# A change to a kernel

A Trainium2 kernel in raw Bass. Each change is traced through the code before it is run; then its result is given, and at the end why.

## The inputs

From the reference program:

~~~python
D_MODEL = 2048
BATCH = 1
SEQ = 512
DEPTH = 1
DEC_BATCH = 1
DEC_SEQ = 32
PAST_LEN = 128
CHUNK = 64
LEFT_CHUNKS = 8
WINDOW = LEFT_CHUNKS * CHUNK
BAND = (LEFT_CHUNKS + 1) * CHUNK
HEAD_DIM = 128
D_A = D_MODEL // 2
N_HEADS_A = D_A // HEAD_DIM
D_M = D_MODEL // 4
N_HEADS_M = D_M // HEAD_DIM
N_MEM = 256
D_RNN = D_MODEL // 4
N_RNN_BLOCKS = 8
RNN_BLOCK = D_RNN // N_RNN_BLOCKS
CONV_B = 4
LRU_C = 8.0
D_FF = 3 * D_MODEL
CONV_F = 3
REL_CLIP = 256
EPS = 1e-6
D_MIX = D_A + D_M + D_RNN
D_IN = 3 * D_A + D_M + 2 * D_RNN
SPLITS = (D_A, 2 * D_A, 3 * D_A, 3 * D_A + D_M, 3 * D_A + D_M + D_RNN)
NEG = -1e30
kernel_name = 'hybrid_stream_chunk_encoder'
~~~

The reference program's inputs, by name, type and shape:

~~~text
x_prompt: float32 [1, 512, 2048]
x_sample: float32 [1, 32, 2048]
cache_a_k: float32 [1, 1, 128, 8, 128]
cache_a_v: float32 [1, 1, 128, 8, 128]
cache_mem_k: float32 [1, 1, 256, 4, 128]
cache_mem_v: float32 [1, 1, 256, 4, 128]
cache_b_conv: float32 [1, 1, 3, 512]
state_b_h: float32 [1, 1, 512]
cache_f_conv: float32 [1, 1, 2, 12288]
mem_prompt: float32 [1, 256, 2048]
g_attn: float32 [1, 2048]
w_in: float32 [1, 2048, 4608]
g_q_a: float32 [1, 128]
g_k_a: float32 [1, 128]
rel_table: float32 [1, 8, 513]
g_q_m: float32 [1, 128]
g_k_m: float32 [1, 128]
g_mem: float32 [1, 2048]
w_mem_kv: float32 [1, 2048, 1024]
conv_b_w: float32 [1, 4, 512]
conv_b_b: float32 [1, 512]
w_rg_a: float32 [1, 8, 64, 64]
b_rg_a: float32 [1, 512]
w_rg_i: float32 [1, 8, 64, 64]
b_rg_i: float32 [1, 512]
lru_lambda: float32 [1, 512]
w_out: float32 [1, 2048, 2048]
g_ffn: float32 [1, 2048]
w_up: float32 [1, 2048, 12288]
conv_f_w: float32 [1, 3, 12288]
conv_f_b: float32 [1, 12288]
w_down: float32 [1, 6144, 2048]
~~~

## The kernel

This version passes the check below. Parts that the changes do not touch are left out, as marked.

~~~python
from contextlib import ExitStack
import concourse.bass as bass
from concourse import mybir
ALU = mybir.AluOpType
ACT = mybir.ActivationFunctionType
F32 = mybir.dt.float32
F32R = mybir.dt.float32r
P = 128
D = 2048
KT = D // P
SEQ, DEC = 512, 32
ROWS = SEQ + DEC
HALF = ROWS // 2
BODY = SEQ - HALF
N_MEM = 256
HA, HM = 8, 4
D_A, D_M, D_RNN = HA * P, HM * P, 512
RT = D_RNN // P
PAST = 128
D_FF = 6144
FT = D_FF // P
CB, CF = 4, 3
K8 = KT // 2
PROD = 7
CHUNKS = 4
K6 = FT // CHUNKS // 2
PAIRS_D = KT // 2
# ... lines 28 to 32 left out
CHUNK = 64
REL = 256
Q_TILES = SEQ // P
# ... lines 36 to 38 left out
U_MEM = 0
U_QX = U_MEM + 2 * HM
U_HEAD = U_QX + 2 * HM
# ... lines 42 to 48 stand in the diff
                  ("g_q_m", 1), ("g_k_m", 1), ("conv_b_w", CB * RT), ("conv_b_b", RT),
                  ("b_rg_a", RT), ("b_rg_i", RT), ("lam", RT), ("h0", RT),
                  ("past_b", (CB - 1) * RT), ("conv_f_w", CF * 2 * FT), ("conv_f_b", 2 * FT),
# ... lines 52 to 55 left out
N_MEMROWS = 0
N_MEMK = 1
N_XROWS = N_MEMK + HM
# ... lines 59 to 84 left out
        for n, step in enumerate(steps):
            table[step] = PROD * c + n
    return table
def encoder(nc, xT, memT, cache_kT, cache_v, cache_mkT, cache_mv, params, rel_table, w_in,
            w_mem_kv, w_rg_a, w_rg_i, w_out, w_up, w_down,
            yT, kT_out, vT_out, mkT_out, mvT_out, b_conv_out, b_h_out, f_conv_out):
    with ExitStack() as ctx:
        def sb(name, shape, dt=F32):
            return ctx.enter_context(nc.sbuf_tensor(name, shape, dt))
        def sem(name):
            return ctx.enter_context(nc.semaphore(name))
# ... lines 96 to 101 left out
        rows = sb("rows", [P, KT, ROWS])
        x_at = here()
        xh = sb("xh", [P, KT, ROWS], F32R)
        xl = sb("xl", [P, KT, ROWS], F32R)
        raw_at = here()
        raw = sb("raw", [P, 2, 16 * P])
        wh_at = here()
        wh = sb("wh", [P, 2, 16 * P], F32R)
        wl_at = here()
# ... lines 111 to 115 left out
        mean_rows = sb("mean_rows", [P, P])
        f_last = sb("f_last", [P, 2 * FT, 4])
        overlay = nc.sbuf_base
        def place(cursor, name, shape, dt=F32):
            size = 4
            for n in shape[1:]:
                size *= n
            t = nc.alloc_sbuf_tensor_at(name, shape, dt, offset=overlay + cursor[0])
            cursor[0] += -(-size // 32) * 32
            return t
        at_a = [0]
# ... lines 127 to 129 left out
        behind_z = list(at_a)
        sq_high = place(at_a, "sq_high", [P, 2, HALF], F32R)
        sq_low = place(at_a, "sq_low", [P, 2, HALF], F32R)
        sq, sd = place(behind_z, "sq", [P, 2, HALF]), place(behind_z, "sd", [P, 2, HALF])
# ... lines 134 to 146 stand in the diff
        scale_q = place(at_a, "scale_q", [P, 2])
        lam = place(at_a, "lam", [P, 7, RT])
        row_max = place(at_a, "row_max", [P, TILES])
        row_neg = place(at_a, "row_neg", [P, TILES])
# ... lines 151 to 155 left out
        def over(name, shape, offset, dt=F32):
            return nc.alloc_sbuf_tensor_at(name, shape, dt, offset=offset)
# ... lines 158 to 189 left out
        pair1_d = over("pair1_d", [P, 4, K6 * P], rows_at)
        stage = [over("stage0", [P, 2, ROWS], rows_at + 16 * K6 * P),
                 over("stage1", [P, 2, ROWS], x_at + 5 * slot_size)]
        y_rest = over("y_rest", [P, 2, ROWS], u_at + slot_size)
# ... lines 194 to 205 stand in the diff
        means = slots[3]
        ext_dram = nc.dram_tensor("bias_by_distance", [HA, EXT], F32, kind="Internal")
# ... lines 208 to 210 left out
        raw_loaded = [sem("raw_loaded0"), sem("raw_loaded1")]
        hi_split = sem("hi_split")
        lo_split = sem("lo_split")
        tile_ready = sem("tile_ready")
        tile_read = sem("tile_read")
        xhi = sem("xhi")
        xlo = sem("xlo")
        rows_used = sem("rows_used")
        params_in = sem("params_in")
        conv_f_in = sem("conv_f_in")
        mem_in = [sem(f"mem_in{n}") for n in range(4)]
        x_in = [sem(f"x_in{n}") for n in range(4)]
# ... lines 223 to 231 left out
        gates_in = sem("gates_in")
        consts = sem("consts")
        set_apart = sem("set_apart")
# ... lines 235 to 241 stand in the diff
        lam_exp = sem("lam_exp")
        squares = sem("squares")
        squares_low = sem("squares_low")
        means_ready = sem("means_ready")
# ... lines 246 to 317 left out
        def col(name, n=0):
            if isinstance(n, int):
                return par[:, PAR[name] + n:PAR[name] + n + 1]
            return par[:, bass.ds(n + PAR[name], 1)]
        def halves(ap):
            return ap.rearrange("p (c n) -> p c n", c=2)
        def k_major(w):
            return w.rearrange("(k p) n -> p k n", p=P)
# ... lines 326 to 335 left out
        def mem_bank(t):
            return slots[t % 2][:, t // 2 % 2, 0:N_MEM]
        def mem_vT(n):
            return vT[:, n % 2 * N_MEM:(n % 2 + 1) * N_MEM]
# ... lines 340 to 347 stand in the diff
            if g < FT:
                return quarter[g % 2][:, q, :]
# ... lines 350 to 356 left out
        def tiles_of(d):
            p = d % PAIRS_D
            first = p if p < 4 else p + 4
            return first, first + 4
        def two_tiles(d):
            first, second = tiles_of(d)
# ... lines 363 to 376 left out
        class Chain:
            def __init__(self, engine, semaphore):
                self.engine, self.semaphore, self.n, self.more = engine, semaphore, 0, 0
            def link(self, instruction):
                self.n += 1
                instruction.then_inc(self.semaphore, 1)
                self.engine.wait_ge(self.semaphore, self.n + self.more)
            def enter(self, i, per):
                self.at, self.per, self.more = self.n, per, per * i
            def leave(self, rounds):
                assert self.n - self.at == self.per, (self.n - self.at, self.per)
                self.n, self.more = self.n + self.per * (rounds - 1), 0
        block = ctx.enter_context(nc.Block())
# ... lines 390 to 403 stand in the diff
                n = keys.shape[1] // P
                sp.dma_start(past[:, a % 2, 0:n, :].rearrange("p c n -> p (c n)"),
                             keys).then_inc(past_in[a % 2], 16)
# ... lines 407 to 413 stand in the diff
                          cache_mv.rearrange("(c p) h d -> h p c d", p=P)[m])
            def head_loads(h, hr, flips=0, logits=0):
# ... lines 416 to 433 left out
            def store_k(h, hr, more=0):
                sp.wait_ge(normed, N_HEAD + 2 * h + 2 + 2 * more)
                apart(sp, more)
                store(kT_out, hr, kT[:, :], k_out)
            def store_v(h, hr, more=0):
                sp.wait_ge(tile_read, U_HEAD + PER_H * (h + 1) + PER_H * more)
                apart(sp, more)
# ... lines 441 to 466 stand in the diff
                    half = slice(CHUNK * b, CHUNK * (b + 1))
                    sp.dma_start(rg[half, g, :, half],
                                 w.rearrange("(t b) i j -> b i t j", b=2)[b]).then_inc(gates_in, 16)
            sp.dma_start(par[:, n_early:], params[:, n_early:]).then_inc(conv_f_in, 16)
            def store_mem_k(n):
                sp.wait_ge(normed, N_MEMK + n + 1)
                sp.dma_start(mkT_out[n], memk[:, n, :]).then_inc(mk_out, 16)
            def store_mem_v(n):
                sp.wait_ge(tile_read, HM + n + 1)
# ... lines 476 to 519 left out
            load(U_OUT, out_w(0))
            load(U_OUT + 1, out_w(1))
            load(U_OUT + 2, out_w(2))
            sp.wait_ge(mixed, RT)
# ... lines 524 to 531 stand in the diff
            def spill(k):
                sp.wait_ge(tile_read, U_OUT + k + 1)
                if k >= 4:
                    sp.wait_ge(spilled[k % 4], 16 * (k // 4))
                sp.dma_start(k_major(yT)[:, k, :], rows[:, k, :]).then_inc(spilled[k % 4], 16)
            def load_quarter(i, q):
                first = i * P + q // 2 * D_FF
                sp.dma_start(quarter[i % 2][:, q, :].rearrange("p (k n) -> p k n", k=K8),
                             k_major(w_up)[:, q % 2 * K8:(q % 2 + 1) * K8, first:first + P]
                             ).then_inc(quarter_in[i % 2][q], 16)
# ... lines 542 to 552 stand in the diff
                spill(k)
            sp.wait_ge(t_lo, 4)
# ... lines 555 to 600 left out
            for g in range(CELLS - 1):
                first = PROD * ((g - FT + PAIRS_D) // PAIRS_D)
# ... lines 603 to 677 left out
        def _(pool):
            chain = Chain(pool, pool_step)
            nc.gpsimd.memset(mean_rows[:], 1.0 / D).then_inc(consts, 1)
            nc.gpsimd.memset(z[:, 0, 0:P], 1.0 / P).then_inc(consts, 1)
            nc.gpsimd.memset(eps[:], EPS).then_inc(consts, 1)
            nc.gpsimd.memset(zero[:], 0.0).then_inc(consts, 1)
            chain.link(nc.gpsimd.memset(ident[:], 0.0))
# ... lines 685 to 722 stand in the diff
                nc.gpsimd.memset(bias[0:CHUNK, h % 2, SEQ - CHUNK:SEQ], MASKED).then_inc(bias_masked, 1)
            mask(0)
# ... lines 725 to 727 left out
            mask(HA - 1)
            pool.wait_ge(flip_read, flips_before(HM + HA))
# ... lines 730 to 736 stand in the diff
                tile = rows[:, k, :]
                if k:
# ... lines 739 to 742 left out
                if k:
                    nc.gpsimd.tensor_tensor(sum1[:], sum1[:], sq1[:], ALU.add).then_inc(sums_x1, 1)
# ... lines 745 to 776 left out
            def add_to_y(i):
# ... lines 778 to 787 left out
                nc.gpsimd.dma_start(two_tiles(d), stage[d % 2][:], accum_op=ALU.add).then_inc(y_out[d % 2], 16)
# ... lines 789 to 797 left out
                    make_t(FT - 1)
            add_to_y(CELLS - 2)
# ... lines 800 to 810 stand in the diff
                    ready(k)
                    src, dst = rows[:, k, first:end], xh[:, k, first:end]
                    if gain is None:
                        nc.scalar.copy(dst, src).then_inc(xhi, 1)
                    else:
                        nc.scalar.mul(dst, src, col(gain, k)).then_inc(xhi, 1)
                    if between and k == at:
                        between()
            def square(n, u, more=0, tiles=0, width=ROWS):
                act.wait_ge(tile_read, u + 1 + tiles)
                act.wait_ge(means_ready, n + more)
                src, dst = (z[:], sq_high[:]) if width == ROWS else \
                    (z[:, 0, 0:width], sq[:, 0, 0:width])
                nc.scalar.activation(dst, src, ACT.Square).then_inc(squares, 1)
            def root(n, more=0, width=ROWS, out=sd):
                act.wait_ge(means_ready, n + 1 + more)
                if n > 0:
                    act.wait_ge(normed, n + more)
                if width == ROWS:
                    dst, src = out[:], means[:, :, 0:HALF]
                else:
                    dst, src = out[:, 0, 0:width], means[:, 0, 0:width]
                nc.scalar.activation(dst, src, ACT.Sqrt, bias=eps[:]).then_inc(roots_ready, 1)
            def exps(a, t, more=0):
                act.wait_ge(logits_ready, TILES * a + t + 1 + TILES * more)
                n, w = (P if t < Q_TILES else DEC), keys(a, t)
                nc.scalar.activation(prob[t][0:n, 0:w], prob[t][0:n, 0:w], ACT.Exp,
                                     bias=row_neg[0:n, t:t + 1],
                                     accum_out=row_sum[0:n, t:t + 1]).then_inc(exps_ready, 1)
            def read_prob(a, t, more=0):
# ... lines 841 to 843 left out
                if t < Q_TILES:
                    n = keys(a, t)
                    nc.scalar.copy(probT[:, at:at + n], flip[:, 0:n]).then_inc(flip_read, 1)
                elif a < HM:
                    nc.scalar.copy(probT[:, at:at + 2 * DEC], flip[:, 0:2 * DEC]).then_inc(flip_read, 1)
                else:
                    chain.link(nc.scalar.copy(probT[:, at:at + DEC], flip[:, 0:DEC]))
                    nc.scalar.copy(probT[0:DEC, at + DEC:at + 2 * DEC],
                                   flip[0:DEC, DEC:2 * DEC]).then_inc(flip_read, 1)
            def read_v(h, s, more=0):
# ... lines 854 to 857 left out
                else:
                    nc.scalar.copy(v_rows[0:DEC, Q_TILES, :], flip[0:DEC, 0:P]).then_inc(flip_read, 1)
# ... lines 860 to 885 left out
            def recurrence(j, beat, last=False):
                if (beat == 2) != last:
                    return
                if beat == 0:
# ... lines 890 to 894 left out
                    nc.scalar.activation(xc[:, SEQ:ROWS], xb[:, at:at + DEC], ACT.Identity,
                                         bias=b, scale=w).then_inc(b_tap, 1)
                if beat in (2, 3):
                    n = beat - 2
                    act.wait_ge(gate_ready, 2 * j + n + 1)
                    nc.scalar.activation(halves((ga, gi)[n]), means[:, :, 0:HALF], ACT.Sigmoid,
                                         bias=col(("b_rg_a", "b_rg_i")[n], j)).then_inc(gate_open, 1)
# ... lines 902 to 907 left out
                if beat == 5:
                    act.wait_ge(ratio_ready, j + 1)
                    nc.scalar.activation(tan, tan, ACT.Sqrt, bias=zero[:]).then_inc(scale_ready, 1)
            def head_norm(beat, h, q_or_k, i=0):
# ... lines 912 to 914 left out
                else:
                    root(n, 4 * i)
            chain = Chain(act, act_step)
            act.wait_ge(consts, 6)
# ... lines 919 to 961 stand in the diff
                if m >= 1:
                    hi(u + 1)
# ... lines 964 to 1017 left out
            def gelu_gate(j):
                act.wait_ge(tile_read, U_GB + j + 1)
# ... lines 1020 to 1024 left out
                if beat in (7, 11):
                    gelu_gate(beat // 4 - 1)
            hi(U_OUT)
# ... lines 1028 to 1034 stand in the diff
                    gelu_gate(3)
                if k >= HA + HM:
                    act.wait_ge(mixed, k - HA - HM + 1)
            split_rows(None, 0, ROWS, o_ready, 11, lambda: hi(U_OUT + 1))
            def hi_x1(k):
                f, n = form_of(k)
                act.wait_ge(tile_read, U_OUT + k + 1)
                if f:
                    nc.scalar.mul(bh[:, 2, n, :], rows[:, k, HALF:ROWS], col("g_ffn", k)).then_inc(b22_hi, 1)
# ... lines 1044 to 1047 left out
                nc.scalar.mul(bh[:, f, n, :], rows[:, k, 0:HALF], col("g_ffn", k)).then_inc(x1_hi, 1)
            def scale_x1(k):
# ... lines 1050 to 1052 left out
                nc.scalar.mul(rows[:, k, :], rows[:, k, :], col("g_ffn", k)).then_inc(x1_scaled, 1)
            def hi_t(dst, src):
                nc.scalar.copy(dst, src).then_inc(t_hi, 1)
            def hi_op(p, i):
                n = at(p, i)
                if n < 2:
                    act.wait_ge(tile_ready, U_END - 1)
                elif n == 2:
                    act.wait_ge(rows_used, X1_UPPER)
# ... lines 1062 to 1074 left out
            def keep_a(i):
# ... lines 1076 to 1078 left out
                if i == 0:
                    act.wait_ge(tile_ready, U_END)
# ... lines 1081 to 1219 left out
        @block.vector
        def _(dve):
# ... lines 1222 to 1230 stand in the diff
                for k in tiles:
                    dve.wait_ge(xhi, count + k + 1)
                    src, high, dst = (t[:, k, first:end] for t in (rows, xh, xl))
                    if gain is None:
                        ins = nc.vector.tensor_tensor(dst, src, high.bitcast(F32), ALU.subtract)
                    else:
                        ins = nc.vector.scalar_tensor_tensor(dst, src, col(gain, k), high.bitcast(F32),
                                                             ALU.mult, ALU.subtract)
                    ins.then_inc(xlo, 1)
                    if between and k == at:
                        between()
# ... lines 1242 to 1245 left out
            def read_z(u, n, more=0, norms=0, width=ROWS):
                dve.wait_ge(normed, n + norms)
                dve.wait_ge(tile_ready, u + 1 + more)
# ... lines 1249 to 1252 left out
                nc.vector.tensor_tensor(dst, src, r, ALU.mult).then_inc(tile_read, 1)
            def read_v(u, v, more=0, more_v=0, width=ROWS):
# ... lines 1255 to 1265 left out
                dve.wait_ge(tile_ready, u + 1 + more)
# ... lines 1267 to 1270 left out
                nc.vector.tensor_tensor(dst, src, r, ALU.mult).then_inc(tile_read, 1)
# ... lines 1272 to 1280 left out
            def square_low(u, count, more=0, norms=0):
                dve.wait_ge(tile_read, u + 1 + more)
# ... lines 1283 to 1322 left out
            def recurrence(j, beat):
                def tap(k):
                    return col("conv_b_w", k * RT + j)
                if beat == 0:
# ... lines 1327 to 1334 left out
                    nc.vector.tensor_tensor(xb[:, at:at + DEC], src[:, 1, BODY:HALF],
                                            rstd[:, 1, BODY:HALF], ALU.mult).then_inc(tile_read, 1)
                    dve.wait_ge(tile_read, u + 1)
# ... lines 1338 to 1342 left out
                if beat == 1:
                    dve.wait_ge(b_tap, j + 1)
                    dve.wait_ge(xb_ready, j + 1)
                    for k in range(CB - 2, -1, -1):
# ... lines 1347 to 1349 left out
                        ins = nc.vector.scalar_tensor_tensor(xc[:, SEQ:ROWS], xb[:, at:at + DEC],
# ... lines 1351 to 1353 left out
                    ins.then_inc(conv_ready, 1)
# ... lines 1355 to 1372 left out
            dve.wait_ge(consts, 6)
# ... lines 1374 to 1377 left out
            link(v.tensor_scalar(L[2], raw_lam, -1.0, None, ALU.mult))
            link(v.tensor_tensor(L[0], L[2], raw_lam, ALU.max))
            v.tensor_scalar(L[2], L[2], 0.0, None, ALU.max)
# ... lines 1381 to 1389 stand in the diff
            link(v.tensor_tensor(L[4], L[1], L[3], ALU.mult))
            link(v.tensor_tensor(L[5], L[4], L[4], ALU.mult))
            link(v.tensor_scalar(L[3], L[5], 1.0 / 15, 1.0 / 13, ALU.mult, ALU.add))
# ... lines 1393 to 1399 left out
            dve.wait_ge(table_in, 16)
            flat = Q_TILES * P - 1 - REL
# ... lines 1402 to 1424 stand in the diff
                    for beat in range(4):
                        recurrence(m - 1, beat)
                        if beat == 0:
                            lo(u + 1)
# ... lines 1429 to 1473 left out
            def read_g(j):
                if j == 0:
                    dve.wait_ge(normed, N_X1ROWS)
                dve.wait_ge(tile_ready, U_GB + j + 1)
                v.tensor_tensor(z[:], psum(U_GB + j), rstd[:], ALU.mult
                                ).then_inc(tile_read, 1)
# ... lines 1480 to 1494 left out
            lo(U_OUT)
            read_g(2)
            mix_g(2)
# ... lines 1498 to 1505 stand in the diff
                if isinstance(mm, int):
                    x = halves(rows[:, mm, :])
                else:
                    x = rows[:, bass.ds(mm, 1), :].rearrange("p o (c n) -> p (o c) n", c=2)
                v.tensor_tensor(x, psum(t), x, ALU.add).then_inc(tile_read, 1)
# ... lines 1511 to 1787 left out
        def _(pe):
            mm = nc.tensor.matmul
            def products(out, weights, high, low, first, last):
                w_high, w_low = weights
                for c, (dst, hs, ls) in enumerate(zip(out, high, low)):
                    mm(dst, w_high, hs, start=first, stop=False)
                    mm(dst, w_high, ls, start=False, stop=False)
# ... lines 1795 to 1813 stand in the diff
                        pe.wait_ge(xlo, first + k + 1)
                    ins = products(out, [x[:, k, :] for x in w], [xh[:, k, a:b] for a, b in n],
                                   [xl[:, k, a:b] for a, b in n], k == 0, k == KT - 1)
                    if k == KT // 2 - 1 and stage_ends:
                        ins.then_inc(rows_used, 1)
                    if k == KT - 1:
                        ins.then_inc(tile_ready, 1)
                    if k % 4 == 3:
                        between(k // 4)
            def mean(n, matrix, square, more=0, width=ROWS):
                if n > 0:
                    pe.wait_ge(roots_ready, n + more)
                if width < ROWS:
                    mm(means[:, 0, 0:width], matrix, square[:, 0:width],
                       start=True, stop=True).then_inc(means_ready, 1)
                    return
                for c in range(2):
                    ins = mm(means[:, c, 0:HALF], matrix, square[:, c * HALF:(c + 1) * HALF],
                             start=True, stop=True)
                ins.then_inc(means_ready, 1)
# ... lines 1834 to 1838 left out
            def head_mean(n, count, more=0):
                pe.wait_ge(squares_low, count + more)
                pe.wait_ge(roots_ready, n + more)
                for c in range(2):
                    mm(means[:, c, 0:HALF], mean_head[:], sq_high[:, c, :], start=True, stop=False)
                    ins = mm(means[:, c, 0:HALF], mean_head[:], sq_low[:, c, :], start=False, stop=True)
                ins.then_inc(means_ready, 1)
            def score(a, t, more=0):
# ... lines 1847 to 1856 left out
                if t < Q_TILES:
                    key = memk[:, a, :] if a < HM else kT[:, 0:keys(a, t)]
                    ins = mm(scores[:, 0:keys(a, t)], q[:, t * P:(t + 1) * P], key, start=True, stop=True)
                elif a < HM:
                    ins = mm(scores[0:DEC, 0:N_MEM], q[:, SEQ:ROWS], cached, start=True, stop=True)
                else:
                    mm(scores[0:DEC, 0:PAST], q[:, SEQ:ROWS], cached[:, 0:PAST], start=True, stop=True)
                    ins = mm(scores[0:DEC, PAST:PAST + DEC], q[:, SEQ:ROWS], kT[:, SEQ:ROWS],
# ... lines 1865 to 1872 left out
            def flip_prob(a, t, more=0):
# ... lines 1874 to 1884 left out
                ins.then_inc(flip_ready, 1)
            def flip_memory(m):
                pe.wait_ge(tile_read, HM + m + 1)
                flip_free(m)
                for c in range(2):
                    ins = turn(flip[:, c * P:(c + 1) * P], mem_vT(m)[:, c * P:(c + 1) * P])
                ins.then_inc(flip_ready, 1)
            def flip_v(h, s, more=0):
                pe.wait_ge(tile_read, U_HEAD + PER_H * (h + 1) + PER_H * more)
                flip_free(flips_before(HM + h) + s, PER_A * more)
                if s == 0:
                    for t in range(Q_TILES):
                        ins = turn(flip[:, t * P:(t + 1) * P], vT[:, t * P:(t + 1) * P])
                else:
                    ins = turn(flip[0:DEC, 0:P], vT[:, SEQ:ROWS])
                ins.then_inc(flip_ready, 1)
            def output(a, s, more=0):
                flip_free(flips_before(a + 1) - 2 + s, PER_A * more)
                if s == 0:
                    for t in range(Q_TILES):
                        n = keys(a, t) // P
                        for c in range(n):
                            value = memv[:, a, c, :] if a < HM else v_rows[:, c, :]
                            at = probT_at(a, t) + c * P
                            ins = mm(flip[:, t * P:(t + 1) * P], value, probT[:, at:at + P],
                                     start=c == 0, stop=c == n - 1)
                else:
                    at = probT_at(a, Q_TILES)
                    mm(flip[:, 0:DEC], past[:, a % 2, 2, :], probT[:, at:at + DEC], start=True, stop=False)
                    if a < HM:
                        ins = mm(flip[:, 0:DEC], past[:, a % 2, 3, :], probT[:, at + DEC:at + 2 * DEC],
                                 start=False, stop=True)
                    else:
                        ins = mm(flip[:, 0:DEC], v_rows[0:DEC, Q_TILES, :],
                                 probT[0:DEC, at + DEC:at + 2 * DEC], start=False, stop=True)
                ins.then_inc(flip_ready, 1)
# ... lines 1921 to 1927 left out
            def band_head(h, beat, i=0):
# ... lines 1929 to 1933 left out
                if 3 <= beat < 3 + TILES:
                    flip_prob(a, beat - 3, more)
# ... lines 1936 to 1941 stand in the diff
                    pe.wait_ge(gate_open, 2 * j + n)
                for c in range(2):
                    ins = mm(means[:, c, 0:HALF], rg[:, n, j, :], xc[:, c * HALF:(c + 1) * HALF],
                             start=True, stop=True)
                ins.then_inc(gate_ready, 1)
            pe.wait_ge(consts, 6)
            def mem_between(u):
# ... lines 1949 to 1955 stand in the diff
                        if what == "k":
                            mem_mean(m)
                        else:
# ... lines 1959 to 1967 stand in the diff
                    if m == 0:
# ... lines 1969 to 1976 stand in the diff
                    memory_head(m - 1, beat)
                    if beat in (2, 3):
                        gate(m - 1, beat - 2)
                def x_b_between(beat, m=m):
                    if beat == (1 if m else 2):
                        if m:
                            pe.wait_ge(gate_open, 2 * m)
# ... lines 1984 to 1990 stand in the diff
                    b = 4 * n + beat
                    if h == 0:
                        if b == 0:
                            output(HM - 2, 1)
                        if b < 8:
                            memory_head(HM - 1, b)
                        if b == 8:
                            output(HM - 1, 1)
                        if b in (2, 3):
                            gate(HM - 1, b - 2)
                    if b in (5, 9):
                        if h == 0:
                            pe.wait_ge(gate_open, 2 * RT)
                        qk = b // 4 - 1
                        head_mean(N_HEAD + 2 * h + qk, HM + 2 * h + qk + 1, 4 * i)
                    if h >= 1:
                        band_head(h - 1, b, i)
# ... lines 2008 to 2014 left out
                        head_unit(h, n, i)
            for j in range(RT):
# ... lines 2017 to 2023 stand in the diff
                if i == 0:
                    ready, count = {1: (x1_lo, K8), 2: (x1_lo, KT), 5: (t_lo, 1), 6: (t_lo, 3),
                                    7: (t_lo, 4), 4: (t_lo, 5), 3: (b22_lo, 1)}[p]
                    pe.wait_ge(ready, count)
# ... lines 2028 to 2031 left out
                if p in (1, 2) and i == 0:
                    pe.wait_ge(tile_read, U_END - 2 + p)
# ... lines 2034 to 2044 left out
                tiles = width(i) // P
                for k in range(tiles):
# ... lines 2047 to 2049 left out
                    ins = mm(out, w_low, high[:, k, :], start=False, stop=k == tiles - 1, skip_group_check=True)
                ins.then_inc(product, 1)
# ... lines 2052 to 2085 left out
    parts = [tiles(a["g_attn"][0]), tiles(a["g_mem"][0]), tiles(a["g_ffn"][0]),
             tiles(a["g_q_a"][0]), tiles(a["g_k_a"][0]), tiles(a["g_q_m"][0]), tiles(a["g_k_m"][0]),
             tiles(a["conv_b_w"][0]), tiles(a["conv_b_b"][0]), tiles(a["b_rg_a"][0]),
             tiles(a["b_rg_i"][0]), tiles(a["lru_lambda"][0]), tiles(a["state_b_h"][0, 0]),
             past(a["cache_b_conv"][0, 0]), tiles(a["conv_f_w"][0]), tiles(a["conv_f_b"][0]),
             past(a["cache_f_conv"][0, 0])]
# ... lines 2092 to 2128 left out
~~~

## The check

Each version is built for the chip and then run in the instruction-level simulator with its race detector on. The run must end, and the outputs must be finite and agree with the reference within bounds. A version can fail by a data race, a semaphore race, a deadlock, NaN or inf, wrong values, a read of memory that it has not written, or a refusal by the build. The simulator fills memory that was never written with NaN and refuses most reads of bytes that still belong to an earlier tile.

## Change 1, to the kernel above

~~~diff
--- before.py
+++ after.py
@@ -42,7 +42,7 @@
 U_GB = U_HEAD + 3 * HA
 U_OUT = U_GB + RT
 U_END = U_OUT + KT
-X1_UPPER = 3
+X1_UPPER = 2
 PAR = {}
 _n = 0
 for _name, _w in (("g_attn", KT), ("g_mem", KT), ("g_ffn", KT), ("g_q_a", 1), ("g_k_a", 1),
@@ -134,13 +134,15 @@
         vT = place(at_a, "vT", [P, ROWS])
         memk = place(at_a, "memk", [P, HM, N_MEM])
         memv = place(at_a, "memv", [P, HM, 2, P])
+        probT = place(at_a, "probT", [P, 10 * P + 2 * DEC])
+        mem_x_at = overlay + at_a[0]
         qT = place(at_a, "qT", [P, ROWS])
         kT = place(at_a, "kT", [P, ROWS])
         v_rows = place(at_a, "v_rows", [P, TILES, P])
         prob = [place(at_a, f"prob{t}", [P, max(t + 1, 2) * P]) for t in range(Q_TILES)]
         prob.append(place(at_a, "prob_s", [P, N_MEM]))
-        probT = place(at_a, "probT", [P, 10 * P + 2 * DEC])
         bias = place(at_a, "bias", [P, 2, SEQ])
+        assert overlay + at_a[0] >= mem_x_at + 4 * KT * N_MEM
         past = place(at_a, "past", [P, 2, 4, P])
         rg = place(at_a, "rg", [P, 2, RT, P])
         xb = place(at_a, "xb", [P, ROWS + 2 * (CB - 1)])
@@ -194,12 +196,14 @@
         assert u_at + slot_size + 8 * ROWS <= rows_at + KT * ROWS * 4 and 5 * slot_size + 8 * ROWS <= 8 * form
         xc, ga, gi, dec, tan = (rows[:, n, :] for n in range(5))
         q_m = [rows[:, 5, :], rows[:, 6, :]]
-        sum0, sq0 = qT[:, :], kT[:, :]
-        mem_squares = [t[:, c, 0:N_MEM] for t in (z, sq, sd) for c in range(2)]
-        mem_squares += [vT[:, 0:N_MEM], vT[:, N_MEM:2 * N_MEM]]
-        x_squares = [bias[:].rearrange("p c n -> p (c n)"), past[:].rearrange("p a c n -> p (a c n)"),
-                   v_rows[:].rearrange("p t n -> p (t n)"), xb[:, CB - 1:]]
-        x_squares = [t[:, 0:ROWS] for t in x_squares]
+        mem_x = over("mem_x", [P, KT, N_MEM], mem_x_at)
+        mem_sq = over("mem_sq", [P, KT, N_MEM], wl_at)
+        mem_sum = z[:, 1, 0:N_MEM]
+        mem_w = [over(f"mem_w{n}", [P, 16 * P], a + 64 * P * half) for n, (a, half) in
+                 enumerate(((wh_at, 0), (wh_at, 1), (raw_at, 0), (raw_at, 1),
+                            (wh_at, 0), (wh_at, 1), (wl_at, 0), (wl_at, 1)))]
+        x_sum = past[:].rearrange("p a c n -> p (a c n)")[:, 0:ROWS]
+        x_sq = [xb[:, CB - 1:CB - 1 + ROWS], rg[:].rearrange("p g t n -> p (g t n)")[:, 0:ROWS]]
         spread, table = probT[0:HA, 0:EXT], probT[0:HA, EXT:EXT + 2 * REL + 1]
         slots = [ctx.enter_context(nc.psum_tensor(f"out{n}", [P, 2, 512], F32)) for n in range(4)]
         scores, flip = slots[2][:, 0, :], slots[2][:, 1, :]
@@ -235,7 +239,11 @@
         pool_step = sem("pool_step")
         dve_step = sem("dve_step")
         act_step = sem("act_step")
-        row_squares = sem("row_squares")
+        mem_w_in = [sem(f"mem_w_in{n}") for n in range(U_QX)]
+        mem_squared = sem("mem_squared")
+        mem_scaled = sem("mem_scaled")
+        x_squared = sem("x_squared")
+        x_summed = sem("x_summed")
         sums_ready = sem("sums_ready")
         prepared = sem("prepared")
         lam_ready = sem("lam_ready")
@@ -340,8 +348,8 @@
         def mem_steps(u):
             return {3: [("k", 0)], 4: [("k", 1)], 5: [("k", 2)], 6: [("k", 3), ("v", 0)],
                     7: [("v", 1), ("v", 2)]}.get(u, [])
-        def x_early(u):
-            return {6: range(0, 6), 7: range(6, KT)}.get(u, range(0))
+        def x_tiles(u):
+            return range(4 * (u - 3), 4 * (u - 2)) if u < U_QX - 1 else range(0)
         def form_of(k):
             return k // K8, k % K8
         def quarter_of(g, q):
@@ -390,14 +398,24 @@
         @block.sync
         def _(sp):
             def load(u, src, more=0):
-                if u >= 2:
-                    sp.wait_ge(hi_split, u - 1 + more)
-                    sp.wait_ge(lo_split, u - 1 + more)
+                if u < U_QX + 2:
+                    sp.wait_ge(tile_ready, u - 5)
+                else:
+                    sp.wait_ge(hi_split, u - U_QX - 1 + more)
+                    sp.wait_ge(lo_split, u - U_QX - 1 + more)
                     apart(sp, more)
                 sp.dma_start(raw[:, u % 2, :].rearrange("p (k n) -> p k n", k=src.shape[1]),
                              src).then_inc(raw_loaded[u % 2], 16)
-            def mem_w(c):
-                return k_major(w_mem_kv)[:, :, c * P:(c + 1) * P]
+            def load_mem_w(u):
+                if u in (4, 5):
+                    sp.wait_ge(tile_ready, u - 3)
+                if u in (6, 7):
+                    sp.wait_ge(sums_ready, 1)
+                sp.dma_start(mem_w[u][:].rearrange("p (k n) -> p k n", k=KT),
+                             k_major(w_mem_kv)[:, :, u * P:(u + 1) * P]).then_inc(mem_w_in[u], 16)
+            def load_x(n):
+                sp.dma_start(rows[:, 4 * n:4 * n + 4, :],
+                             k_major(xT)[:, 4 * n:4 * n + 4, :]).then_inc(x_in[n], 16)
             def in_w(c):
                 return k_major(w_in)[:, :, bass.ds(c, P)]
             def load_past(a, keys, values):
@@ -407,7 +425,7 @@
                 sp.dma_start(past[:, a % 2, 2:2 + n, :], values).then_inc(past_in[a % 2], 16)
             def m_past(m):
                 if m == 0:
-                    sp.wait_ge(sums_ready, 2)
+                    sp.wait_ge(means_ready, N_XROWS + 1)
                 if m >= 2:
                     sp.wait_ge(flip_ready, flips_before(m - 1))
                 load_past(m, cache_mkT[m],
@@ -441,26 +459,25 @@
                 store(vT_out, hr, vT[:, :], v_out)
             n_early = PAR["conv_f_w"]
             sp.dma_start(par[:, 0:n_early], params[:, 0:n_early]).then_inc(params_in, 16)
-            load(0, mem_w(0))
+            load_mem_w(0)
             for n in range(4):
-                sp.dma_start(rows[:, 4 * n:4 * n + 4, 0:N_MEM],
+                sp.dma_start(mem_x[:, 4 * n:4 * n + 4, :],
                              k_major(memT)[:, 4 * n:4 * n + 4, :]).then_inc(mem_in[n], 16)
-            load(1, mem_w(1))
+            load_mem_w(1)
+            load_mem_w(2)
+            load_x(0)
+            load_mem_w(3)
+            load_x(1)
+            load_mem_w(4)
+            load_x(2)
             sp.dma_start(table, rel_table).then_inc(table_in, 16)
-            load(2, mem_w(2))
-            load(3, mem_w(3))
-            load(4, mem_w(4))
+            load_mem_w(5)
+            load_x(3)
+            load_mem_w(6)
+            load_mem_w(7)
+            load(U_QX, in_w(3 * D_A))
             sp.wait_ge(spread_ready, 1)
             sp.dma_start(ext_dram.ap(), spread).then_inc(ext_stored, 16)
-            sp.wait_ge(xhi, KT)
-            sp.wait_ge(xlo, KT)
-            sp.wait_ge(sums_ready, 1)
-            for n in range(4):
-                sp.dma_start(rows[:, 4 * n:4 * n + 4, :],
-                             k_major(xT)[:, 4 * n:4 * n + 4, :]).then_inc(x_in[n], 16)
-                if n < 3:
-                    load(5 + n, mem_w(5 + n))
-            load(U_QX, in_w(3 * D_A))
             sp.wait_ge(rg_zeroed, 1)
             for g, w in enumerate((w_rg_a, w_rg_i)):
                 for b in range(2):
@@ -524,8 +541,8 @@
             sp.dma_start(b_conv_out, b_last[:]).then_inc(small_out, 16)
             sp.dma_start(b_h_out, h_last[:]).then_inc(small_out, 16)
             load(U_OUT + 3, out_w(3))
-            sp.wait_ge(xhi, 4 * KT)
-            sp.wait_ge(xlo, 4 * KT)
+            sp.wait_ge(xhi, 2 * KT)
+            sp.wait_ge(xlo, 2 * KT)
             for n in range(4):
                 sp.dma_start(rows[:, 4 * n:4 * n + 4, :],
                              k_major(xT)[:, 4 * n:4 * n + 4, :]).then_inc(x_again[n], 16)
@@ -542,11 +559,11 @@
             for n in range(4, KT):
                 load(U_OUT + n, out_w(n))
                 spill(n - 4)
-            sp.wait_ge(lo_split, U_END - 1)
+            sp.wait_ge(lo_split, U_END - U_QX - 1)
             load_quarter(0, 0)
             load_quarter(0, 1)
             spill(KT - 4)
-            sp.wait_ge(lo_split, U_END)
+            sp.wait_ge(lo_split, U_END - U_QX)
             load_quarter(0, 2)
             load_quarter(0, 3)
             for k in range(KT - 3, KT):
@@ -685,38 +702,22 @@
             nc.gpsimd.affine_select(out=ident[:], in_=ident[:], compare_op=ALU.not_equal, fill=1.0,
                                     base=0, pattern=[[-1, P]], channel_multiplier=1
                                     ).then_inc(consts, 1)
+            nc.gpsimd.memset(xb[:, 0:CB - 1], 0.0).then_inc(consts, 1)
+            for k in range(1, KT):
+                pool.wait_ge(mem_squared, k + 1)
+                first = mem_sq[:, 0, :] if k == 1 else mem_sum
+                add = nc.gpsimd.tensor_tensor(mem_sum, first, mem_sq[:, k, :], ALU.add)
+                if k < KT - 1:
+                    chain.link(add)
+            add.then_inc(sums_ready, 1)
+            for k in range(1, KT):
+                pool.wait_ge(x_squared, k + 1)
+                if k > 1:
+                    pool.wait_ge(x_summed, k - 1)
+                first = x_sq[0] if k == 1 else x_sum
+                nc.gpsimd.tensor_tensor(x_sum, first, x_sq[k % 2], ALU.add).then_inc(x_summed, 1)
+            pool.wait_ge(x_summed, KT - 1)
             nc.gpsimd.memset(rg[:], 0.0).then_inc(rg_zeroed, 1)
-            nc.gpsimd.memset(xb[:, 0:CB - 1], 0.0).then_inc(consts, 1)
-            def sum_squares(total, square, width, ready, squared=[]):
-                for k in range(KT):
-                    ready(k)
-                    tile = rows[:, k, 0:width]
-                    if k == 0:
-                        chain.link(nc.gpsimd.tensor_tensor(total[:, 0:width], tile, tile, ALU.mult))
-                        continue
-                    if k < KT - len(squared):
-                        term = square[:, 0:width]
-                        chain.link(nc.gpsimd.tensor_tensor(term, tile, tile, ALU.mult))
-                    else:
-                        term = squared[k - KT]
-                    add = nc.gpsimd.tensor_tensor(total[:, 0:width], total[:, 0:width], term, ALU.add)
-                    if k < KT - 1:
-                        chain.link(add)
-                add.then_inc(sums_ready, 1)
-            def mem_ready(k):
-                if k < KT - len(mem_squares):
-                    pool.wait_ge(mem_in[k // 4], 16)
-                else:
-                    pool.wait_ge(row_squares, k - (KT - len(mem_squares)) + 1)
-            sum_squares(sum0, sq0, N_MEM, mem_ready, mem_squares)
-            pool.wait_ge(sums_ready, 1)
-            pool.wait_ge(means_ready, N_MEMROWS + 1)
-            def x_ready(k):
-                if k < KT - len(x_squares):
-                    pool.wait_ge(x_in[k // 4], 16)
-                else:
-                    pool.wait_ge(row_squares, len(mem_squares) + k - (KT - len(x_squares)) + 1)
-            sum_squares(sum0, sq0, ROWS, x_ready, x_squares)
             def mask(h, i=0):
                 pool.wait_ge(bias_in[h % 2], 16 * (h // 2 + 1) + 16 * i)
                 apart(pool, i)
@@ -730,7 +731,7 @@
             pool.wait_ge(mixed, RT)
             pool.wait_ge(k_out, 16 * HA)
             pool.wait_ge(v_out, 16 * HA)
-            pool.wait_ge(xlo, 4 * KT)
+            pool.wait_ge(xlo, 2 * KT)
             pool.wait_ge(small_out, 16 * 2)
             def square_x1(k):
                 pool.wait_ge(tile_read, U_OUT + k + 1)
@@ -800,11 +801,10 @@
         @block.scalar
         def _(act):
             def hi(u, more=0, tiles=0):
-                if u:
-                    act.wait_ge(hi_split, u + more)
-                act.wait_ge(raw_loaded[u % 2], 16 * (u // 2 + 1) + 8 * more)
-                if u >= 2:
-                    act.wait_ge(tile_ready, u - 1 + tiles)
+                if u > U_QX:
+                    act.wait_ge(hi_split, u - U_QX + more)
+                act.wait_ge(raw_loaded[u % 2], 16 * ((u - U_QX) // 2 + 1) + 8 * more)
+                act.wait_ge(tile_ready, u - 3 if u < U_QX + 2 else u - 1 + tiles)
                 nc.scalar.copy(wh[:, u % 2, :], raw[:, u % 2, :]).then_inc(hi_split, 1)
             def split_rows(gain, first, end, ready, at=11, between=None, tiles=range(KT)):
                 for k in tiles:
@@ -919,43 +919,34 @@
             act.wait_ge(params_in, 16)
             act.wait_ge(prepared, 1)
             nc.scalar.activation(lam[:, 1, :], lam[:, 0, :], ACT.Exp, scale=-1.0).then_inc(lam_exp, 1)
-            hi(0)
-            split_rows("g_mem", 0, N_MEM, lambda k: act.wait_ge(mem_in[k // 4], 16))
-            hi(1)
-            for n, term in enumerate(mem_squares):
-                nc.scalar.activation(term, rows[:, KT - len(mem_squares) + n, 0:N_MEM], ACT.Square
-                                     ).then_inc(row_squares, 1)
+            for k in range(KT):
+                act.wait_ge(mem_in[k // 4], 16)
+                nc.scalar.activation(mem_sq[:, k, :], mem_x[:, k, :], ACT.Square).then_inc(mem_squared, 1)
             def read_mem_v(n):
                 act.wait_ge(flip_ready, n + 1)
                 nc.scalar.copy(memv[:, n], flip[:, 0:N_MEM].rearrange("p (c n) -> p c n", c=2)
                                ).then_inc(flip_read, 1)
-            def x_ready(k):
+            def split_x(k):
                 act.wait_ge(x_in[k // 4], 16)
-            hi(2)
-            hi(3)
+                nc.scalar.mul(xh[:, k, :], rows[:, k, :], col("g_attn", k)).then_inc(xhi, 1)
+                if k >= 2:
+                    act.wait_ge(x_summed, max(1, k - 2))
+                nc.scalar.activation(x_sq[k % 2], rows[:, k, :], ACT.Square).then_inc(x_squared, 1)
             root(N_MEMROWS, width=N_MEM)
             for u in range(3, U_QX):
-                hi(u + 1)
+                heads = [n for what, n in mem_steps(u) if what == "k"]
+                for n in heads:
+                    square(N_MEMK + n, n, width=N_MEM)
+                for k in x_tiles(u):
+                    split_x(k)
+                for n in heads:
+                    root(N_MEMK + n, width=N_MEM)
                 for what, n in mem_steps(u):
-                    if what == "k":
-                        square(N_MEMK + n, n, width=N_MEM)
-                        root(N_MEMK + n, width=N_MEM)
-                tiles = x_early(u)
-                split_rows("g_attn", N_MEM, ROWS, x_ready, tiles=tiles[:6])
-                if u in (6, 7):
-                    read_mem_v(u - 6)
-                split_rows("g_attn", N_MEM, ROWS, x_ready, tiles=tiles[6:])
-            for n, term in enumerate(x_squares):
-                nc.scalar.activation(term, rows[:, KT - len(x_squares) + n, :], ACT.Square
-                                     ).then_inc(row_squares, 1)
-            def x_rest_ready(k):
-                if k == 0:
-                    act.wait_ge(rows_used, 1)
-                if k == KT // 2:
-                    act.wait_ge(tile_ready, U_QX)
-            split_rows("g_attn", 0, N_MEM, x_rest_ready, tiles=range(KT // 4))
-            read_mem_v(2)
-            split_rows("g_attn", 0, N_MEM, x_rest_ready, 11, lambda: hi(U_QX + 1), range(KT // 4, KT))
+                    if what == "v":
+                        read_mem_v(n)
+                if u == U_QX - 2:
+                    hi(U_QX)
+            hi(U_QX + 1)
             read_mem_v(HM - 1)
             for m in range(HM):
                 u = U_QX + 2 * m
@@ -1028,7 +1019,7 @@
             gelu_gate(2)
             def o_ready(k):
                 if k == 0:
-                    act.wait_ge(rows_used, 2)
+                    act.wait_ge(rows_used, 1)
                     act.wait_ge(flip_read, flips_before(HM + HA))
                 if k == KT // 2:
                     act.wait_ge(tile_ready, U_OUT)
@@ -1222,9 +1213,11 @@
             chain = Chain(dve, dve_step)
             link = chain.link
             def lo(u, more=0):
-                if u:
-                    dve.wait_ge(lo_split, u + more)
-                dve.wait_ge(hi_split, u + 1 + more)
+                if u > U_QX:
+                    dve.wait_ge(lo_split, u - U_QX + more)
+                if u < U_QX + 2:
+                    dve.wait_ge(tile_ready, u - 1)
+                dve.wait_ge(hi_split, u - U_QX + 1 + more)
                 nc.vector.tensor_tensor(wl[:, u % 2, :], raw[:, u % 2, :],
                                         wh[:, u % 2, :].bitcast(F32), ALU.subtract).then_inc(lo_split, 1)
             def split_rows(count, gain, first, end, at=11, between=None, tiles=range(KT)):
@@ -1381,9 +1374,10 @@
             v.tensor_copy(mean_head[:], z[:, 0, 0:P])
             v.tensor_scalar(scale_q[:, 0:1], col("g_q_a"), P ** -0.5, None, ALU.mult)
             v.tensor_scalar(scale_q[:, 1:2], col("g_q_m"), P ** -0.5, None, ALU.mult).then_inc(prepared, 1)
-            lo(0)
-            split_rows(0, "g_mem", 0, N_MEM)
-            lo(1)
+            for k in range(KT):
+                dve.wait_ge(mem_squared, k + 1)
+                v.tensor_scalar(mem_x[:, k, :], mem_x[:, k, :], col("g_mem", k), None, ALU.mult
+                                ).then_inc(mem_scaled, 1)
             dve.wait_ge(lam_exp, 1)
             link(v.tensor_scalar(L[3], L[1], 2.0, None, ALU.add))
             link(v.reciprocal(L[3], L[3]))
@@ -1402,23 +1396,20 @@
             v.tensor_copy(spread[:, 0:flat], table[:, 2 * REL:2 * REL + 1].to_broadcast([HA, flat]))
             v.tensor_copy(spread[:, flat:EXT], table[:, 2 * REL:2 * REL - (EXT - flat):-1]
                           ).then_inc(spread_ready, 1)
-            lo(2)
-            lo(3)
             row_factor(N_MEMROWS, sd, N_MEM)
             for u in range(3, U_QX):
-                for step, (what, n) in enumerate(mem_steps(u)):
+                for what, n in mem_steps(u):
                     if what == "k":
                         read_z(n, N_MEMK + n, width=N_MEM)
                     else:
                         read_v(HM + n, n, width=N_MEM)
-                    if step == 0:
-                        lo(u + 1)
+                split_rows(0, "g_attn", 0, ROWS, tiles=x_tiles(u))
+                for what, n in mem_steps(u):
                     if what == "k":
                         normalise(N_MEMK + n, memk[:, n, :], col("g_k_m"), width=N_MEM)
-                split_rows(KT, "g_attn", N_MEM, ROWS, tiles=x_early(u))
-            split_rows(2 * KT, "g_attn", 0, N_MEM, tiles=range(KT // 4))
+            lo(U_QX)
             read_v(U_QX - 1, HM - 1, width=N_MEM)
-            split_rows(2 * KT, "g_attn", 0, N_MEM, 11, lambda: lo(U_QX + 1), range(KT // 4, KT))
+            lo(U_QX + 1)
             for m in range(HM):
                 u = U_QX + 2 * m
                 if m >= 1:
@@ -1498,8 +1489,8 @@
             def last_gate():
                 read_g(3)
                 mix_g(3)
-            split_rows(3 * KT, None, 0, ROWS, KT // 2 - 1, last_gate, range(KT // 2))
-            split_rows(3 * KT, None, 0, ROWS, 11, lambda: lo(U_OUT + 1), range(KT // 2, KT))
+            split_rows(KT, None, 0, ROWS, KT // 2 - 1, last_gate, range(KT // 2))
+            split_rows(KT, None, 0, ROWS, 11, lambda: lo(U_OUT + 1), range(KT // 2, KT))
             def add_mix(m, mm, more=0):
                 t = U_OUT + m
                 dve.wait_ge(tile_ready, t + 1 + more)
@@ -1795,19 +1786,28 @@
                 for c, (dst, hs) in enumerate(zip(out, high)):
                     ins = mm(dst, w_low, hs, start=False, stop=last)
                 return ins
-            def unit(u, between=lambda beat: None, more=0, first=None, width=ROWS, tiles=None, bank=None,
+            def mem_unit(u, between):
+                pe.wait_ge(mem_w_in[u], 16)
+                if u >= 4:
+                    pe.wait_ge(tile_read, u - 3)
+                for k in range(KT):
+                    if u == 0:
+                        pe.wait_ge(mem_scaled, k + 1)
+                    ins = mm(mem_bank(u), mem_w[u][:, k * P:(k + 1) * P], mem_x[:, k, :],
+                             start=k == 0, stop=k == KT - 1)
+                    if k == KT - 1:
+                        ins.then_inc(tile_ready, 1)
+                    if k % 4 == 3:
+                        between(k // 4)
+            def unit(u, between=lambda beat: None, more=0, first=None, tiles=None, bank=None,
                      stage_ends=False):
-                pe.wait_ge(lo_split, u + 1 + more)
+                pe.wait_ge(lo_split, u - U_QX + 1 + more)
                 t = u
                 tiles = more if tiles is None else tiles
                 slot = slots[t % 2] if bank is None else slots[bank]
-                reuse = 4 if t < U_QX else 2
-                if t >= reuse:
-                    pe.wait_ge(tile_read, t - reuse + 1 + tiles)
-                n = [(0, width)] if width < HALF else [(0, HALF), (HALF, ROWS)]
+                pe.wait_ge(tile_read, t - 1 + tiles)
+                n = [(0, HALF), (HALF, ROWS)]
                 out = [slot[:, c, 0:b - a] for c, (a, b) in enumerate(n)]
-                if width < HALF:
-                    out = [mem_bank(t)]
                 w = [buf[:, u % 2, :].rearrange("p (k n) -> p k n", k=KT) for buf in (wh, wl)]
                 for k in range(KT):
                     if first is not None:
@@ -1936,6 +1936,8 @@
                 if beat in (8, 9):
                     output(a, beat - 8, more)
             def gate(j, n):
+                if j == 0 and n == 0:
+                    pe.wait_ge(gates_in, 16 * 4)
                 pe.wait_ge(conv_ready, j + 1)
                 pe.wait_ge(roots_ready, N_QM + j + 1)
                 if j or n:
@@ -1949,7 +1951,7 @@
                 def between(beat):
                     if u == 2 and beat == 1:
                         pe.wait_ge(sums_ready, 1)
-                        mean(N_MEMROWS, mean_rows[:], sum0, width=N_MEM)
+                        mean(N_MEMROWS, mean_rows[:], mem_sum, width=N_MEM)
                     for n, (what, m) in enumerate(mem_steps(u)):
                         if beat != (2, 3)[n]:
                             continue
@@ -1959,9 +1961,7 @@
                             flip_memory(m)
                 return between
             for u in range(U_QX):
-                unit(u, mem_between(u), width=N_MEM, first=0 if u == 0 else None,
-                     stage_ends=u == U_QX - 1)
-            pe.wait_ge(gates_in, 16 * 4)
+                mem_unit(u, mem_between(u))
             for m in range(HM):
                 u = U_QX + 2 * m
                 def q_between(beat, m=m):
@@ -1969,8 +1969,8 @@
                         if beat == 2:
                             flip_memory(HM - 1)
                         if beat == 3:
-                            pe.wait_ge(sums_ready, 2)
-                            mean(N_XROWS, mean_rows[:], sum0)
+                            pe.wait_ge(x_summed, KT - 1)
+                            mean(N_XROWS, mean_rows[:], x_sum)
                         return
                     if beat == 0 and m >= 2:
                         output(m - 2, 1)
@@ -1984,7 +1984,7 @@
                         head_mean(N_QM + m, m + 1)
                     if m:
                         memory_head(m - 1, 4 + beat)
-                unit(u, q_between, first=2 * KT if m == 0 else None)
+                unit(u, q_between, first=0 if m == 0 else None)
                 unit(u + 1, x_b_between)
             def head_unit(h, n, i=0):
                 def between(beat):
@@ -2017,7 +2017,7 @@
                 unit(U_GB + j, lambda beat, j=j: band_head(HA - 1, 4 * j + beat),
                      stage_ends=j == RT - 1)
             for m in range(KT):
-                unit(U_OUT + m, first=3 * KT if m == 0 else None, stage_ends=m == KT - 1)
+                unit(U_OUT + m, first=KT if m == 0 else None, stage_ends=m == KT - 1)
             pe.wait_ge(flip_read, flips_before(HM + HA))
             def multiply(p, i):
                 n = at(p, i)
~~~

### Trace

1. The diff, in order.
- `X1_UPPER` goes from 3 to 2.
- `probT` moves ahead of `qT`. `mem_x_at` marks the bytes after it, and an assert covers the overlay.
- `sum0`, `sq0`, `mem_squares` and `x_squares` go. `mem_x`, `mem_sq`, `mem_sum`, eight `mem_w`, `x_sum` and `x_sq` come.
- `row_squares` is replaced by `mem_w_in`, `mem_squared`, `mem_scaled`, `x_squared` and `x_summed`.
- `x_tiles` replaces `x_early`.
- SP: new `load` waits, `load_mem_w`, `load_x`, the start order, the `m_past(0)` wait, and the `xhi`/`xlo`/`lo_split` constants.
- Pool: two summing loops; the `rg` memset comes after them.
- ACT and DVE: `hi`/`lo` start at `U_QX`; new squares, scaling and whole-row splits.
- PE: `mem_unit` with direct F32 products, a narrower `unit`, and a later `gates_in` wait.

2. Sizes. `U_QX` is 8. One `mem_w` is 16*128*4 = 8192 bytes, and `64*P*half` is 8192, so each fills half of `raw`, `wh` or `wl`. `mem_sq` is 16*256*4 = 16384, all of `wl`. `mem_x` is 16384. From `qT` on, the bytes are 2176+2176+2560+5632+1024+4096 = 17664, so the assert holds and `past` is untouched. The last 2816 bytes of `mem_x` lie in `bias`. `probT`, with `table` and `spread` in it, now lies outside. No arena growth arises.

3. Can a weight slab be overwritten too soon? Slabs 4 and 5 replace 0 and 1 in `wh` after `tile_ready` 1 and 2. Slabs 6 and 7 replace `mem_sq` after `sums_ready` 1, which the Pool raises on its last add, and only the Pool reads `mem_sq`. `load(8)` fills raw half 0 (slab 2) after `tile_ready >= 3`; `load(9)` takes slab 3 after 4. `hi(8)` overwrites slab 4 after 5, and `hi(9)` slab 5 after 6. `lo(8)` overwrites slab 6 after 7, and `lo(9)` slab 7 after 8. Each count is exactly the last reader.

4. Split counts. `hi(8)` wants `raw_loaded[0]` at 16, its first load; `hi(10)` wants 32. `load(10)` wants `hi_split` and `lo_split` at 1, which `hi(8)` and `lo(8)` give. `unit(8)` wants `lo_split` 1. `lo(9)` wants `lo_split` 1 and `hi_split` 2. At the end, `U_END - U_QX` is the total number of splits. These agree.

5. `xhi` and `xlo`. The memory split vanishes, and x is split once: `x_tiles(3)` is 0..3, then 4..7, 8..11, and 12..15 at u=6; u=7 is empty. That gives KT, and the mixed rows give 2*KT. SP and Pool wait for 2*KT; the DVE uses base KT; PE uses `first=0` and `first=KT`. `rows_used` now rises only in the last `U_GB` unit and the last `U_OUT` unit, matching 1 in `o_ready` and 2 in `X1_UPPER`.

6. Memory data. ACT squares `mem_x[k]` and raises `mem_squared`; the DVE waits `k + 1` before scaling in place; PE waits `mem_scaled, k + 1` in unit 0, which covers later units in PE order. The Pool's first add takes squares 0 and 1 after `mem_squared` 2, and later adds are linked through `chain`. The last one raises `sums_ready`. `mem_sum` is `z[:, 1, 0:256]`, while the early users of z (`read_z` at that width) take `z[:, 0, 0:width]`. Its mean waits `sums_ready`. Are the products legal? F32 weights and F32 moving operands, N = 256, give 1 KiB inside one bank. The bank alternates over slots 0 and 1.

7. PSUM reuse. `mem_unit(4)` waits `tile_read` 1, and unit 7 waits 4. The DVE reads units in the order 0,1,2,3,4 (u=6), 5,6 (u=7), 7. `unit(8)` takes both halves of slot 0 after `tile_read` 7, covering unit 6; `unit(9)` waits for 8. No collision appears.

8. The x ring. `x_sq[0]` is `xb[:, 3:547]` and `x_sq[1]` is the first 544 floats of `rg`. ACT at k=2 waits `x_summed` 1, which consumed 0 and 1. At k=3 it waits 1; at k=4 it waits 2, the add that read square 2; at k=15 it waits 13. The Pool at k waits `x_squared` k+1 and its own `x_summed` k-1. So a buffer is refilled only after its reader completed. The `rg` memset waits `x_summed` 15, and the rg DMAs follow `rg_zeroed`. PE's wait for `gates_in` 64 moved to `gate(0, 0)`, the first reader of `rg`.

9. `x_sum` sits in `past`. `m_past(0)` waits `means_ready, N_XROWS + 1` = 6, raised by the second matmul of the x mean. `past[1]` shares floats 512..543, but its load is issued after that wait on the SP. The race is closed.

10. Could the start deadlock? SP holds slab 4 for `tile_ready` 1, which needs `mem_scaled`; that DVE loop precedes `dve.wait_ge(table_in, 16)`. `consts` reaches 6 before the Pool sums, since the `xb` memset now stands ahead. Slab 5 needs unit 1; slab 6 needs the Pool; `load(8)` needs unit 2. At u=3 ACT squares head 0 after `tile_read` 1, then splits 0..3, then takes the root. The DVE runs `read_z`, the same split, then `normalise`, so neither waits on the other's later half. `rg_zeroed` needs `split_x(15)` at u=6, before any need of the later SP entries.

11. Does the stronger `m_past(0)` wait make a cycle? The mean stands after unit 8's last product; it needs `load(8)`, `lo(8)`, all x splits, `roots_ready` 5 and `flip_memory(3)`, whose `read_v(7)` precedes `lo(9)`. None of this needs `hi(9)`. It does need DVE reads 6 and 7 into `vT`, which may wait for the stores of memory values 0 and 1. Whether those stores stand ahead of `m_past(0)` on the SP is in lines left out. This stays open.

12. Who else overwrites `mem_x`? `bias` loads are in `head_loads`, left out. If they follow `m_past(0)`, they come after all eight memory units. `qT`, `kT` and `prob` get their first writes from results of units from 8 on, so after `tile_ready` 8. `rows[:, 0..6]` get reused after `normed` for x, which follows the mean, `x_summed` and hence ACT's last square.

13. Weighing. Every printed count agrees. The riskiest new access is the load of `past` over `x_sum`, closed by `sp.wait_ge(means_ready, N_XROWS + 1)`. The leftover risk is a cycle through that same wait, or a bias load ordered by hidden lines. A pass is the forecast, with deadlock as the next most likely.

Verdict before the run: it passes the check (chance of passing: 75 in 100).

### Result

The version passed the check. It also gave the right result on a Trainium2 chip.

## Why change 1 passed

A near version deadlocked:

~~~text
DeadlockException: Deadlock detected!
simulate(): machine quiescent with 7 timeline(s) still parked — deadlock:
  The program has branches, so an instruction said to be still to come may never run.
  Core 0: PE is stuck at I-12284 (EventSemaphore, just before kernel.py:1831): sums_ready (Sem151) is 1 and must be >= 2. Everything found on this core that adds to it has run; PL I-1536 (TensorTensor, kernel.py:709) is the last in program order.
[cut]
~~~

From that version to this one:

~~~diff
--- before.py
+++ after.py
@@ -1970,5 +1970,5 @@
                             flip_memory(HM - 1)
                         if beat == 3:
-                            pe.wait_ge(sums_ready, 2)
+                            pe.wait_ge(x_summed, KT - 1)
                             mean(N_XROWS, mean_rows[:], x_sum)
                         return
~~~

The easiest break is the x mean on PE. The old kernel raised `sums_ready` twice, once for each call of `sum_squares`. The new Pool code raises it once, at `add.then_inc(sums_ready, 1)`, after the memory sum. The x loop runs `for k in range(1, KT)` and raises `x_summed` on each add: 15 times with KT = 16.

The line that keeps it right is `pe.wait_ge(x_summed, KT - 1)` before `mean(N_XROWS, mean_rows[:], x_sum)`. It asks for 15, exactly what the loop yields, and the last add is the one that completes `x_sum`.

The near version kept `pe.wait_ge(sums_ready, 2)`. Its message says PE is stuck at I-12284 with `sums_ready` at 1, and that PL I-1536, a TensorTensor, is the last to add to it. All that adds to it has run, so 2 never comes. The deciding rule, that a wait must be within the increments made, comes from the code and the message. The skill's architecture page adds that engines synchronise only through semaphores, so nothing else frees PE.

The trace in hindsight. The forecast was right, but no step tested the deciding line. Step 8 recounts the Pool side to `x_summed` 15, and step 6 notes that the last memory add raises `sums_ready`. Step 11 lists what the mean needs and omits PE's own `x_summed` wait, so a leftover `sums_ready` 2 would have passed unseen.

The totals 17664 and 2816, the tile counts and the ring waits 1, 1, 2 and 13 recount correctly.

Steps 11 and 12 rested partly on left-out lines: the order of the memory-value stores, the `bias` loads, and the reuse of `rows`. The pass settles the doubts about the cycle and the bias race for the checked run, and the chip run gave the right result.

To carry over. When a change replaces a shared producer by loops with separate semaphores, count the increments left on the old semaphore and match every wait on it, across engines, to one that still exists.
